# A change to a kernel

A Trainium2 kernel in raw Bass. Each change is traced through the code before it is run; then its result is given, and at the end why.

## The inputs

From the reference program:

~~~python
D_MODEL = 1024
BATCH = 1
SEQ = 256
DEPTH = 1
DEC_BATCH = 8
DEC_SEQ = 1
PAST_LEN = 2048
PAGE_SIZE = 128
BRANCH_W = D_MODEL // 2
SWA_HEAD_DIM = 64
SWA_HEADS = BRANCH_W // SWA_HEAD_DIM
SWA_KV_HEADS = 2
WINDOW = 128
SWA_BLOCK = 128
GDN_HEAD_DIM = 128
GDN_HEADS = BRANCH_W // GDN_HEAD_DIM
CONV_WIDTH = 4
GDN_CHUNK = 64
MEM_LEN = 256
MEM_HEADS = 4
MEM_HEAD_DIM = BRANCH_W // MEM_HEADS
N_BRANCH = 3
N_EXPERTS = 32
TOP_K = 4
D_FF = D_MODEL
SWIGLU_LIMIT = 7.0
SWIGLU_ALPHA = 1.702
MOE_BLOCK = 128
EPS = 1e-6
SWA_Q_W = SWA_HEADS * SWA_HEAD_DIM
SWA_KV_W = SWA_KV_HEADS * SWA_HEAD_DIM
GDN_W = GDN_HEADS * GDN_HEAD_DIM
GDN_CONV_W = 3 * GDN_W
MEM_W = MEM_HEADS * MEM_HEAD_DIM
GATE_W = N_BRANCH * D_MODEL
IN_SPLITS = (SWA_Q_W, SWA_KV_W, SWA_KV_W, GDN_W, GDN_W, GDN_W, GDN_W, GDN_HEADS, GDN_HEADS, MEM_W, GATE_W)
IN_WIDTH = sum(IN_SPLITS)
IN_OFFSETS = tuple(int(o) for o in np.cumsum(IN_SPLITS)[:-1])
kernel_name = 'hybrid_swa_gdn_mem_moe_step'
~~~

The reference program's inputs, by name, type and shape:

~~~text
x_prompt: float32 [1, 256, 1024]
x_sample: float32 [8, 1, 1024]
cache_swa_k: float32 [1, 8, 128, 2, 64]
cache_swa_v: float32 [1, 8, 128, 2, 64]
state_gdn: float32 [1, 8, 4, 128, 128]
state_conv: float32 [1, 8, 3, 1536]
cache_mem_k: float32 [1, 8, 256, 4, 128]
cache_mem_v: float32 [1, 8, 256, 4, 128]
mem_prompt: float32 [1, 256, 1024]
ln1_gain: float32 [1, 1024]
w_in: float32 [1, 1024, 6408]
q_norm_swa: float32 [1, 64]
k_norm_swa: float32 [1, 64]
swa_sinks: float32 [1, 8]
conv_w: float32 [1, 4, 1536]
a_log: float32 [1, 4]
dt_bias: float32 [1, 4]
gdn_norm: float32 [1, 128]
q_norm_mem: float32 [1, 128]
k_norm_mem: float32 [1, 128]
mem_norm: float32 [1, 1024]
w_mem_kv: float32 [1, 1024, 1024]
w_branch: float32 [1, 3, 512, 1024]
w_out: float32 [1, 1024, 1024]
ln2_gain: float32 [1, 1024]
w_router: float32 [1, 1024, 32]
b_router: float32 [1, 32]
w_mlp1: float32 [1, 32, 1024, 2048]
b_mlp1: float32 [1, 32, 2048]
w_mlp2: float32 [1, 32, 1024, 1024]
b_mlp2: float32 [1, 32, 1024]
~~~

## The kernel

This version passes the check below. Parts that the changes do not touch are left out, as marked.

~~~python
from contextlib import ExitStack
import concourse.bass as bass
from concourse import mybir
F32 = mybir.dt.float32
BF16 = mybir.dt.bfloat16
I32 = mybir.dt.int32
U32 = mybir.dt.uint32
ALU = mybir.AluOpType
ACT = mybir.ActivationFunctionType
AX = mybir.AxisListType.X
P = 128
D = 1024
# ... lines 13 to 62 left out
CHAINS = {
# ... lines 64 to 72 left out
    "pe_memory": [("ms_q_ps", 1), ("ms_qb", 8), ("ms_rows", 1), ("ms_pT_ps", 1), ("ms_o_ps", 8), ("ms_oT", 2)],
# ... lines 74 to 97 left out
def build_program(nc, ctx, A, O):
# ... lines 99 to 104 left out
    def sem(name):
        if name not in where:
            return handle(name)
        chain, i = where[name]
        signalled[name] = signalled.get(name, 0) + 1
        for before_it, count in CHAINS[chain][:i]:
            assert signalled.get(before_it, 0) == count, (name, before_it)
        assert signalled[name] <= CHAINS[chain][i][1], name
        return handle(chain)
# ... lines 114 to 125 left out
    arena = ctx.enter_context(nc.sbuf_tensor("arena", [P, ARENA], F32))
# ... lines 127 to 135 left out
    ident, ones, tri_strict = take(P), take(P), take(P)
# ... lines 137 to 191 left out
    B = [ctx.enter_context(nc.psum_tensor(f"bank{i}", [P, 512], F32)) for i in range(8)]
# ... lines 193 to 323 left out
    pick8 = grid(Kn_flat, P)
    q_nat8 = cols(Vm_flat, 0, 512)
# ... lines 326 to 375 left out
    def bc(v, n):
        return v.unsqueeze(len(v.shape)).broadcast_to([*v.shape, n])
# ... lines 378 to 454 left out
    def _(pool):
        def step(ins):
            link(pool, "pool_step", ins)
        step(pool.memset(arena[:, 0:3 * P], 1.0))
        step(pool.affine_select(out=ident, in_=ident, compare_op=ALU.is_equal, fill=0.0, base=0,
# ... lines 460 to 462 left out
        step(pool.affine_select(out=tri_incl, in_=tri_incl, compare_op=ALU.is_ge, fill=0.0, base=0,
                                pattern=[[1, P]], channel_multiplier=-1))
        step(pool.affine_select(out=tri_strict, in_=tri_strict, compare_op=ALU.is_gt, fill=0.0, base=0,
                                pattern=[[1, P]], channel_multiplier=-1))
        d16 = diag16.rearrange("p (a b) -> p a b", b=16)
        step(pool.affine_select(out=d16, in_=d16, compare_op=ALU.is_ge, fill=0.0, base=0,
                                pattern=[[-16, 8], [0, 16]], channel_multiplier=1))
        step(pool.affine_select(out=d16, in_=d16, compare_op=ALU.is_ge, fill=0.0, base=15,
                                pattern=[[16, 8], [0, 16]], channel_multiplier=-1))
        b64 = blk64.rearrange("p (a b) -> p a b", b=64)
        step(pool.affine_select(out=b64, in_=b64, compare_op=ALU.is_ge, fill=0.0, base=0,
                                pattern=[[-64, 2], [0, 64]], channel_multiplier=1))
# ... lines 475 to 479 left out
        step(pool.affine_select(out=neg_dist[:, 0:P], in_=neg_dist[:, 0:P], compare_op=ALU.is_ge, fill=NEG, base=0,
                                pattern=[[-1, P]], channel_multiplier=1))
        step(pool.affine_select(out=neg_dist[:, P:3 * P], in_=neg_dist[:, P:3 * P], compare_op=ALU.is_ge, fill=NEG,
                                base=P, pattern=[[-1, 2 * P]], channel_multiplier=1))
        step(pool.affine_select(out=neg_dist[:, P:3 * P], in_=neg_dist[:, P:3 * P], compare_op=ALU.is_ge, fill=NEG,
                                base=0, pattern=[[1, 2 * P]], channel_multiplier=-1))
# ... lines 486 to 542 left out
    def _(pe):
        def mm(out, lhsT, rhs, start=True, stop=True):
            return nc.tensor.matmul(out, lhsT, rhs, start=start, stop=stop, skip_group_check=True)
        def tr(out, in_):
            n = in_.shape[0]
            return nc.tensor.transpose(out, in_, ident[0:n, 0:n])
# ... lines 549 to 567 left out
        for c, (a, n) in enumerate(TOK):
            ins = mm(B[4][:, a:a + n], rs_col[0:n, c:c + 1].broadcast_to([n, P]), ident[0:n, 0:n])
        ins.then_inc(sem("rs_b"), 1)
        def turn_mem():
            pe.wait_ge(*at("mem_landed", 16))
            pe.wait_ge(*at("rsm_inv", 1))
            for c in range(2):
                ins = mm(B[4][:, P * c:P * c + P], rs_col[:, 3 + c:4 + c].broadcast_to([P, P]), ident)
# ... lines 576 to 594 left out
        def late(n, after=None, blocks=range(KD), scores=None):
# ... lines 596 to 751 left out
        late(14, after=10, blocks=range(0, 2))
# ... lines 753 to 774 left out
        late(16, after=14)
        pe.wait_ge(*at("ss_p", 1))
        mm(B[3][:, 0:64], ss_pb[0:64, :], ident[0:64, 0:64])
# ... lines 778 to 793 left out
        for c in range(2):
            for h in range(H_G):
                ins = mm(B[3 + c][:, P * h:P * h + P], beta_n[:, c, h:h + 1].broadcast_to([P, P]), ident)
# ... lines 797 to 828 left out
                for h in range(H_G):
                    m = 4 * c + h
                    out = bank[:, P * h:P * h + P]
                    ins = tr(out, inv[a][:, m, :]) if kind == "turn" else mm(out, inv[a][:, m, :], inv[b][:, m, :])
                ins.then_inc(sem("inv_ps"), 1)
            if s == 0:
                pe.wait_ge(*at("gd_kdec", 2))
                late(17)
            else:
                n, q = 18 + (s - 1) // 4, (s - 1) % 4
                late(n, after=n - 2 if n > 18 else None, blocks=range(2 * q, 2 * q + 2))
        for c in range(2):
            pe.wait_ge(*at(*inverse_out(len(INVERSE) - 1, c)))
        pe.wait_ge(*at("gd_vbeta", 2))
        def per_head(bank, left, right, name, **kw):
            for h in range(H_G):
                ins = mm(bank[:, P * h:P * h + P], left(h), right(h), **kw)
            if name:
                ins.then_inc(sem(name), 1)
        pe.wait_ge(*at("late_out", 23))
        T_inv = inv[3]
        per_head(B[1], lambda h: T_inv[:, h, :], lambda h: v_beta[:, h, :], "gd_v0")
        late(23, blocks=range(0, 2))
        pe.wait_ge(*at("gd_v0_evac", 1))
        per_head(B[2], lambda h: k_dec[:, h, :], lambda h: v_new[:, h, :], "gd_s1")
        per_head(B[3], lambda h: v_new[:, h, :], lambda h: intra[:, h, :], "gd_o0")
        late(23, blocks=range(2, 4))
        pe.wait_ge(*at("gd_s1_evac", 1))
        per_head(B[4], lambda h: cv[:, 4 + h, P:2 * P], lambda h: s_one[:, h, :], "gd_ks")
        late(23, blocks=range(4, 6))
        pe.wait_ge(*at("gd_r", 1))
        per_head(B[1], lambda h: T_inv[:, 4 + h, :], lambda h: r_new[:, h, :], "gd_v1")
        late(23, blocks=range(6, 8))
        pe.wait_ge(*at("gd_v1_evac", 1))
        for h in range(H_G):
            mm(B[5][:, P * h:P * h + P], s_one[:, h, :], q_dec[:, h, :], stop=False)
            ins = mm(B[5][:, P * h:P * h + P], v_new[:, h, :], intra[:, 4 + h, :], start=False)
        ins.then_inc(sem("gd_o1"), 1)
        per_head(B[2], lambda h: k_dec[:, 4 + h, :], lambda h: v_new[:, h, :], "gd_s2")
        stay_awake(B[0], 3, T)
        pe.wait_ge(*at("gdn_state_ready", 1))
        pe.wait_ge(*at("gs_kq", 1))
        for i in range(32):
            if i % 16 == 0:
                has_landed(pe, PC_STATE + i // 16)
            g, j = i % 4, i // 4
            ins = mm(B[j // 4][32 * g:32 * g + 32, P * (j % 4):P * (j % 4) + P], gs[:, 2 * i:2 * i + 32],
                     slot(PC_STATE + i // 16)[:, P * (i % 16):P * (i % 16) + P])
        ins.then_inc(sem("gs_ps"), 1)
        mm(B[2][:, 0:32], ones, gs_qk)
        mm(B[2][:, 32:96], ones[0:8, :], gs_dg[0:8, :]).then_inc(sem("gs_sums"), 1)
        late(24)
        pe.wait_ge(*at("gs_half_dve", 1))
        pe.wait_ge(*at("gs_half_act", 1))
        for j in range(8):
            ins = tr(B[5 + j // 4][:, P * (j % 4):P * (j % 4) + P], gs_by_row[:, P * j:P * j + P])
        ins.then_inc(sem("gs_back"), 1)
        late(25, after=24)
        pe.wait_ge(*at("gs_v", 1))
        tr(B[2][:, 0:P], vn_copies)
        tr(B[2][:, P:2 * P], k_copies).then_inc(sem("gs_rows"), 1)
        late(26, after=25)
        pe.wait_ge(*at("late_out", 24))
        for j in range(8):
            t, g = j // 4, j % 4
            if g == 0:
                pe.wait_ge(*at("gs_mask", t + 1))
            if j == 7:
                late(27, after=26, blocks=range(0, 4))
                pe.wait_ge(*at("gs_state_ready", 1))
            mm(B[OUTER_BANKS[j]][:, :], gs_nat[32 * g:32 * g + 32, P:2 * P],
               vn_mask[t][32 * g:32 * g + 32, :, :].rearrange("p a b -> p (a b)")).then_inc(sem("gs_outer"), 1)
        late(27, after=26, blocks=range(4, 8))
        pe.wait_ge(*at("gs_state_ready", 8))
        for h in range(H_M):
            ins = tr(B[0][0:NB, P * h:P * h + P], qm[:, h, 2 * P:T])
        ins.then_inc(sem("ms_q_ps"), 1)
        norm_sums(3, ones, sq3)
        pe.wait_ge(*at("hn_rt", 21))
        pe.wait_ge(*at("ms_q", 1))
# ... lines 909 to 915 stand in the diff
        pe.wait_ge(*at("late_out", 28))
        pe.wait_ge(*at("ms_s", 4))
        pe.wait_ge(*at("ms_s_act", 4))
        for c in range(2):
            ins = tr(B[0][0:32, P * c:P * c + P], ms_T[:, 32 * c:32 * c + 32])
        ins.then_inc(sem("ms_rows"), 1)
        branch(1, [2, 3])
        pe.wait_ge(*at("ms_p", 1))
        for c in range(2):
            ins = tr(B[1][:, 32 * c:32 * c + 32], ms[0:32, P * c:P * c + P])
        ins.then_inc(sem("ms_pT_ps"), 1)
        branch(1, [4])
        pe.wait_ge(*at("ms_pT", 1))
        for b in range(NB):
            i = PC_MV + b // 2
            has_landed(pe, i)
            v = grid(slot(i), 512)
            for c in range(2):
                ins = mm(B[2 + b // 4][32 * (b % 4):32 * (b % 4) + 32, :], ms_pT[:, 32 * c:32 * c + 32],
                         v[:, 2 * (b % 2) + c, :], start=(c == 0), stop=(c == 1))
            ins.then_inc(sem("ms_o_ps"), 1)
        branch(1, [5])
        for j in range(2):
            pe.wait_ge(*at("ms_o_evac", j + 1))
            for h in range(H_M):
                ins = tr(B[j][:, P * h:P * h + P], ms_pv[:, j, P * h:P * h + P])
            ins.then_inc(sem("ms_oT"), 1)
        branch(1, [6, 7])
        pe.wait_ge(*at("ms_done", 1))
        branch(2)
        def router_round(i):
            pe.wait_ge(*at("x1", 4 * i + 4))
            for k in range(4 * i, 4 * i + 4):
                g = 32 * (k % 4)
                ins = mm(B[5][g:g + 32, 0:T], w_rt[:, k, :], xT[:, k, :], start=(i == 0), stop=(i == 1))
            ins.then_inc(sem("lg_ps"), 1)
        def square_round(i):
            pe.wait_ge(*at("ln_sq", 4 * i + 6))
            for k in range(4 * i, 4 * i + 4):
                g = 32 * (k % 4)
                ins = mm(B[6][g:g + 32, 0:T], ones[:, 0:32], G[:, k, :], start=(i == 0), stop=(i == 1))
            ins.then_inc(sem("sq_ps"), 1)
        def rows_of_h2(c, j):
            a, n = TOK[c]
            pe.wait_ge(*at("gain_x", 4 * j + 4))
            for k in range(4):
                ins = tr(B[H2_BANKS[c][j]][0:n, P * k:P * k + P], hT[:, 4 * j + k, a:a + n])
            ins.then_inc(sem("h2_nat_ps"), 1)
        pe.wait_ge(*at("merged", 24))
        for d in range(8):
            i = PC_OUT + d // 2
            has_landed(pe, i)
            w = grid(slot(i), 256)
            if d >= 4:
                pe.wait_ge(*at("x1", d - 3))
            for k in range(KD):
                ins = mm(B[d % 4][:, 0:T], w[:, k, P * (d % 2):P * (d % 2) + P], mT[:, k, :], start=(k == 0), stop=(k == KD - 1))
            ins.then_inc(sem("out_ps"), 1)
        pe.wait_ge(*at("wrt_ready", 1))
        router_round(0)
        pe.wait_ge(*at("x1", 8))
        router_round(1)
        square_round(0)
        square_round(1)
        rows_of_h2(0, 0)
        rows_of_h2(0, 1)
        pe.wait_ge(*at("lgT", 1))
        pe.wait_ge(*at("sqT", 1))
        for c, (a, n) in enumerate(TOK):
            mm(B[4][0:n, 64 * c + 32:64 * c + 33], sqT[:, a:a + n], fold[:, 0:1])
            ins = mm(B[4][0:n, 64 * c:64 * c + 32], lgT[:, a:a + n], fold)
        ins.then_inc(sem("lg_nat"), 1)
        rows_of_h2(1, 0)
        rows_of_h2(1, 1)
        rows_of_h2(2, 0)
        rows_of_h2(2, 1)
        stay_awake(B[5], 2)
        pe.wait_ge(*at("sel", 1))
        for c, (a, n) in enumerate(TOK):
            for i in range(c):
# ... lines 996 to 1148 left out
        def turn_x(c, half):
            a, n = TOK[c]
            for i in range(4):
                mm(OB[half][c][0:n, P * i:P * i + P], xT[:, 4 * half + i, a:a + n], ident, start=(i == 0), stop=False)
# ... lines 1153 to 1178 left out
        def step(ins):
            link(act, "act_step", ins)
# ... lines 1181 to 1280 left out
        step(fn(gt1, gt1, ACT.Ln, bias=1.0))
# ... lines 1282 to 1491 left out
    def _(dve):
        v = nc.vector
        def step(ins):
            link(dve, "dve_step", ins)
# ... lines 1496 to 1533 left out
        for g in range(4):
            for t in range(2):
                a = 36 * g + 16 * t
                v.tensor_copy(own_item[32 * g:32 * g + 32, 4 * t:4 * t + 4], ident[32 * g:32 * g + 32, a:a + 4])
            v.tensor_copy(fold[32 * g:32 * g + 32, :], ident[32 * g:32 * g + 32, 32 * g:32 * g + 32])
# ... lines 1539 to 1549 left out
        v.tensor_tensor(w_rt, w_rt, bc(colp[:, LN2:LN2 + 8], 32), ALU.mult).then_inc(sem("wrt_ready"), 1)
# ... lines 1551 to 1556 left out
        step(v.tensor_tensor(kn8, kn8, bc(stat[:, 8:16], P), ALU.mult))
# ... lines 1558 to 1612 left out
        v.tensor_tensor(mm_s, mm_s, bc(stat[:, 16:24], NP_TOK), ALU.mult).then_inc(sem("mm_p"), 1)
# ... lines 1614 to 1641 left out
        v.tensor_tensor(sw_s3[:, :, 0:P], sw_s3[:, :, 0:P], bc(stat[:, 32:40], P), ALU.mult)
        v.tensor_tensor(sw_s3[:, :, P:3 * P], sw_s3[:, :, P:3 * P], bc(stat[:, 40:48], 2 * P),
# ... lines 1644 to 1654 left out
        v.tensor_tensor(ss_prod3, q_bd3, bc(qsk[:, 4, NP_TOK:T], 8), ALU.mult).then_inc(sem("ss_q"), 1)
# ... lines 1656 to 1674 left out
        step(v.tensor_tensor(ss_o3, grid(B[3][:, 0:64], 8), bc(vsT[:, NP_TOK:T], 8), ALU.mult))
# ... lines 1676 to 1712 left out
        for s, (kind, a, b, what) in enumerate(INVERSE):
            for c in range(1 if what[0] == "copy" else 2):
# ... lines 1715 to 1718 left out
                if what[0] == "parts":
# ... lines 1720 to 1722 left out
                    step(v.tensor_tensor(inv[3][:, g4, :], mid(ident, 4), inv[1][:, g4, :], ALU.subtract))
                    ins = v.tensor_tensor(inv[0][:, g4, :], inv[0][:, g4, :], mid(diag16, 4), ALU.mult)
                elif what[0] == "copy":
                    ins = v.tensor_copy(inv_flat[what[1]][:, own], ps)
                elif what[0] == "add":
                    ins = v.tensor_tensor(inv_flat[what[1]][:, own], inv_flat[what[1]][:, own], ps, ALU.add)
                else:
                    ins = v.tensor_tensor(inv_flat[what[1]][:, own], inv_flat[what[1]][:, own], ps, ALU.subtract)
                ins.then_inc(sem("inv"), 1)
        dve.wait_ge(*at("gd_s1", 1))
        v.tensor_copy(s_one.rearrange("p k n -> p (k n)"), B[2][:, :]).then_inc(sem("gd_s1_evac"), 1)
        dve.wait_ge(*at("gd_o0", 1))
        v.tensor_copy(oT[:, 4:8, 0:P], grid(B[3][:, :], P))
        dve.wait_ge(*at("gd_ks", 1))
        dve.wait_ge(*at("gd_vbeta", 2))
        for h in range(H_G):
            ins = v.scalar_tensor_tensor(r_new[:, h, :], B[4][:, P * h:P * h + P], g_sm[:, 44 + h:45 + h], v_beta[:, 4 + h, :],
                                         ALU.mult, ALU.add)
        ins.then_inc(sem("gd_r"), 1)
        dve.wait_ge(*at("gd_o1", 1))
        step(v.tensor_copy(oT[:, 4:8, P:2 * P], grid(B[5][:, :], P)))
        dve.wait_ge(*at("gd_s2", 1))
        for h in range(H_G):
            ins = v.scalar_tensor_tensor(s_one[:, h, :], s_one[:, h, :], g_sm[:, 28 + h:29 + h], B[2][:, P * h:P * h + P],
                                         ALU.mult, ALU.add)
        ins.then_inc(sem("gdn_state_ready"), 1)
        def by_bh(u):
            return u.rearrange("p h b -> p b h")
        kq4 = gs_kq.rearrange("p (b h) c -> p b h c", h=4)
        ks_, qs_ = cv[:, 4:8, NP_TOK:T], cv[:, 0:4, NP_TOK:T]
        bh = lambda u: u.rearrange("p (b h) -> p b h", h=4)
        dve.wait_ge(*at("gdn_state_ready", 1))
        v.tensor_copy(kq4[:, :, :, 0], by_bh(ks_))
        v.tensor_copy(kq4[:, :, :, 1], by_bh(qs_))
        v.tensor_tensor(bh(gs_qk), by_bh(ks_), by_bh(qs_), ALU.mult)
        dve.wait_ge(*at("gd_v1", 1))
        dg = gs_dg[0:8, :].rearrange("p (s b h) -> p s b h", s=2, h=4)
        v.tensor_tensor(dg[:, 0], bc(ident[0:8, 0:8], 4), mid(beta_n[0:8, 2, :], 8), ALU.mult)
        dve.wait_ge(*at("gs_eg", 1))
        v.tensor_tensor(dg[:, 1], bc(ident[0:8, 0:8], 4), mid(gt1[0:8, 2, :], 8), ALU.mult).then_inc(sem("gs_kq"), 1)
        dve.wait_ge(*at("gs_ps", 1))
        v.tensor_copy(gs_by_row[:, 0:512], B[0][:, :]).then_inc(sem("gs_half_dve"), 1)
        dve.wait_ge(*at("gs_sums", 1))
        step(v.tensor_copy(gs_bc, B[2][:, 0:96]))
        dve.wait_ge(*at("gs_back", 1))
        for j in range(2):
            ins = v.tensor_copy(gs_sq[:, 16 * j:16 * j + 16, :].rearrange("p (j g) c -> p j g c", g=4),
                                B[5 + j][:, :].rearrange("p (j g x) -> p j g x", g=4, x=32)[:, :, :, 0:2])
        step(ins)
        sq = gs_sq
        step(v.tensor_tensor(gs_t, sq[:, :, 0], gs_bc[:, 64:96], ALU.mult))
        step(v.tensor_tensor(bh(gs_t), by_bh(cv[:, 8:12, NP_TOK:T]), bh(gs_t), ALU.subtract))
        step(v.tensor_tensor(gs_vn, gs_t, gs_bc[:, 32:64], ALU.mult))
        step(v.tensor_tensor(gs_bc[:, 0:32], gs_bc[:, 0:32], gs_vn, ALU.mult))
        step(v.tensor_tensor(gs_qk, sq[:, :, 1], gs_bc[:, 64:96], ALU.mult))
        v.tensor_tensor(by_bh(oT[:, 4:8, NP_TOK:T]), bh(gs_qk), bh(gs_bc[:, 0:32]), ALU.add)
        v.tensor_copy(grid(vn_copies, 32), mid(gs_vn, 4))
        v.tensor_copy(grid(k_copies, 32), gs_kq[:, :, 0].unsqueeze(1).broadcast_to([P, 4, 32])).then_inc(sem("gs_v"), 1)
        for j in range(2):
            i = PC_STATE + j
            has_landed(dve, i)
            v.tensor_tensor(s_out3[:, 16 * j:16 * j + 16, :], grid(slot(i), P), bc(gs_bc[:, 64 + 16 * j:80 + 16 * j], P),
                            ALU.mult).then_inc(sem("state_used"), 1)
        dve.wait_ge(*at("gs_rows", 1))
        step(v.tensor_copy(gs_nat, B[2][:, 0:2 * P]))
        for t in range(2):
            v.tensor_tensor(vn_mask[t], mid(gs_nat[:, 0:P], 4), bc(own_item[:, 4 * t:4 * t + 4], P),
                            ALU.mult).then_inc(sem("gs_mask"), 1)
        for j in range(8):
            dve.wait_ge(*at("gs_outer", j + 1))
            dst = s_out[:, 512 * j:512 * j + 512]
            v.tensor_tensor(dst, dst, B[OUTER_BANKS[j]][:, :], ALU.add).then_inc(sem("gs_state_ready"), 1)
        def merge(j, chunks=range(8)):
            n = BRANCHES[j]
            for d in chunks:
                dve.wait_ge(*at("branch", 8 * j + d + 1))
                ps = B[4 + d % 4][:, 0:T]
                if j == 0:
                    v.tensor_tensor(mT[:, d, :], ps, gates[:, 8 * n + d, :], ALU.mult).then_inc(sem("merged"), 1)
                else:
# ... lines 1803 to 1809 stand in the diff
        for b in range(NB):
            i = PC_MK + b // 2
            has_landed(dve, i)
            dve.wait_ge(*at("ms_qb", b + 1))
            if b >= 3 and b % 2:
                dve.wait_ge(*at("ms_s_act", b // 2))
            kb = grid(slot(i)[:, 1024 * (b % 2):1024 * (b % 2) + 1024], 512)
            prod = mk_prod[b % 2]
            v.tensor_tensor(prod.rearrange("p (c h) d -> p c (h d)", c=2), kb, mid(B[1 + b % 2][:, :], 2),
                            ALU.mult).then_inc(sem("ms_mul"), 1)
            if b % 2 == 0:
                dve.wait_ge(*at("ms_mul", b + 1))
                v.reduce_sum(ms_T4[:, :, b, :], prod.rearrange("p (c h) d -> p c h d", c=2), AX).then_inc(sem("ms_s"), 1)
            if b == 0:
                dve.wait_ge(*at("gates", 1))
            merge(0, [b])
            if b % 2 == 0:
                dve.wait_ge(*at("ms_s", b // 2 + 1))
            if b == 3:
                norm_scale(3, lambda i: oT[:, 4 + i, :], lambda i: column(C_GDN))
                dve.wait_ge(*at("hn_done", 21))
                v.tensor_tensor(oT_flat[:, 4 * T:8 * T], oT_flat[:, 4 * T:8 * T], zT_flat, ALU.mult).then_inc(sem("o_ready"), 1)
        dve.wait_ge(*at("ms_rows", 1))
        step(v.tensor_copy(ms[0:32, :], B[0][0:32, 0:256]))
        step(v.tensor_reduce(stat[0:32, 0:1], ms[0:32, :], AX, ALU.max))
        v.tensor_scalar(stat[0:32, 1:2], stat[0:32, 0:1], -(HD_M ** -0.5), None, ALU.mult).then_inc(sem("ms_m"), 1)
        dve.wait_ge(*at("gates", 2))
        merge(1, [0])
        dve.wait_ge(*at("ms_e", 1))
        step(v.reciprocal(stat[0:32, 2:3], stat[0:32, 2:3]))
        v.tensor_scalar(ms[0:32, :], ms[0:32, :], stat[0:32, 2:3], None, ALU.mult).then_inc(sem("ms_p"), 1)
        merge(1, [1])
        dve.wait_ge(*at("ms_pT_ps", 1))
        v.tensor_copy(ms_pT, B[1][:, 0:64]).then_inc(sem("ms_pT"), 1)
        merge(1, [2, 3, 4])
        for j in range(2):
            dve.wait_ge(*at("ms_oT", j + 1))
            for h in range(H_M):
                a = P * h + 16 * j + h
                ins = v.tensor_copy(oT[:, 8 + h, NP_TOK + 4 * j:NP_TOK + 4 * j + 4], B[j][:, a:a + 109:36])
        ins.then_inc(sem("ms_done"), 1)
        merge(1, range(5, 8))
        dve.wait_ge(*at("gates", 3))
        merge(2)
        for d in range(8):
            dve.wait_ge(*at("out_ps", d + 1))
            v.tensor_tensor(xT[:, d, :], xT[:, d, :], B[d % 4][:, 0:T], ALU.add).then_inc(sem("x1"), 1)
        step(v.memset(lg_n, 0.0))
        v.memset(top_flat, 0.0)
        step(v.memset(top_i, 0))
        dve.wait_ge(*at("gdn_stored", 1))
        dve.wait_ge(*at("sq_ps", 2))
        v.tensor_copy(sqT, B[6][:, 0:T]).then_inc(sem("sqT"), 1)
        dve.wait_ge(*at("rs_root", 1))
        v.reciprocal(rs_n[:, 0:2], rs_n[:, 0:2])
        v.reciprocal(rs_n[0:NB, 2:3], rs_n[0:NB, 2:3]).then_inc(sem("rs_ready"), 1)
        dve.wait_ge(*at("rs_ready", 1))
        for c, (a, n) in enumerate(TOK):
            ins = v.scalar_tensor_tensor(lg_n[0:n, c, :], B[4][0:n, 64 * c:64 * c + 32], rs_n[0:n, c:c + 1], brow_b[0:n, :],
                                         ALU.mult, ALU.add)
        step(ins)
        for c, (a, n) in enumerate(TOK):
            ins = v.max(top_v[0:n, c, :], lg_n[0:n, c, :])
        step(ins)
        for c, (a, n) in enumerate(TOK):
            v.max_index(top_i[0:n, c, :], top_v[0:n, c, :], lg_n[0:n, c, :])
        v.tensor_tensor(top_p, top_v[:, :, 0:4], top_v[:, :, 0:1].broadcast_to([P, 3, 4]), ALU.subtract).then_inc(sem("top"), 1)
        dve.wait_ge(*at("top", 1))
        step(v.tensor_copy(top_f, top_i))
        step(v.tensor_tensor(hot4, iota32.unsqueeze(1).unsqueeze(1).broadcast_to([P, 3, 4, 32]), bc(top_f[:, :, 0:4], 32), ALU.is_equal))
        v.tensor_reduce(sel_n, hot4.rearrange("p c k e -> p c e k"), AX, ALU.add).then_inc(sem("sel"), 1)
        dve.wait_ge(*at("top_e", 1))
        dve.wait_ge(*at("moe_ready", 1))
        step(v.tensor_reduce(top_s, top_p, AX, ALU.add))
        step(v.reciprocal(top_s, top_s))
        step(v.tensor_tensor(top_p, top_p, bc(top_s, 4), ALU.mult))
        step(v.tensor_tensor(hot4, hot4, bc(top_p, 32), ALU.mult))
        v.tensor_reduce(gate_n, hot4.rearrange("p c k e -> p c e k"), AX, ALU.add).then_inc(sem("gate_ready"), 1)
        dve.wait_ge(*at("rank", 1))
        v.scalar_tensor_tensor(pos_n[:, 0:2, :], grid(B[5][:, 0:64], 32), 1.0, sel_n[:, 0:2, :], ALU.add, ALU.mult)
# ... lines 1890 to 1925 left out
        def activate(pair, u, half, b1):
# ... lines 1927 to 1930 left out
            v.tensor_tensor(grid(t, BLK), grid(B[2 + half][:, :], BLK), bc(own, BLK), ALU.add).then_inc(sem("e_step"), 1)
# ... lines 1932 to 2027 left out
~~~

## The check

Each version is built for the chip and then run in the instruction-level simulator with its race detector on. The run must end, and the outputs must be finite and agree with the reference within bounds. A version can fail by a data race, a semaphore race, a deadlock, NaN or inf, wrong values, a read of memory that it has not written, or a refusal by the build. The simulator fills memory that was never written with NaN and refuses most reads of bytes that still belong to an earlier tile. The race detector takes semaphore waits and drains, with what follows from them, as order. Queue order serves between TensorE's matmuls and transposes, except in the row-tile case below; on another engine it does not order a compute instruction's write after an earlier compute instruction's read, whatever the distance. It also counts as data races, when nothing orders them, two engines on one PSUM bank and 32-partition quadrant, reads included; two matmuls from different row tiles of one tiling mode into one bank and quadrant; and two Pool instructions in which different Q7 cores both read or both write the same 16 partitions, the cores being counted from each operand's start partition. A wait on an engine's compute instruction covers its earlier compute instructions. Most reads of SBUF or PSUM bytes last written under another tensor's name are refused, padding included.

## Change 1, to the kernel above

~~~diff
--- before.py
+++ after.py
@@ -909,7 +909,7 @@
         for b in range(NB):
             if b >= 2:
                 pe.wait_ge(*at("ms_mul", b - 1))
-            mm(B[1 + b % 2][:, :], pick8[0:8, b, :], q_nat8[0:8, :]).then_inc(sem("ms_qb"), 1)
+            mm(B[1 + b % 2][:, :], pick8[:, b, :], q_nat8).then_inc(sem("ms_qb"), 1)
             branch(0, [b])
         pe.wait_ge(*at("o_ready", 1))
         branch(1, [0, 1])
@@ -1803,7 +1803,8 @@
                     step(v.tensor_tensor(mtmp[:, d % 2, :], ps, gates[:, 8 * n + d, :], ALU.mult))
                     v.tensor_tensor(mT[:, d, :], mT[:, d, :], mtmp[:, d % 2, :], ALU.add).then_inc(sem("merged"), 1)
         dve.wait_ge(*at("gd_s2", 1))
-        v.tensor_copy(pick8[0:8, :, :], bc(ident[0:8, 0:8], P))
+        step(v.memset(q_nat8, 0.0))
+        v.tensor_copy(pick8, bc(ident[:, 0:8], P))
         dve.wait_ge(*at("ms_q_ps", 1))
         v.tensor_copy(q_nat8[0:8, :], B[0][0:8, :]).then_inc(sem("ms_q"), 1)
         ms_T4 = ms_T.rearrange("p (c b h) -> p c b h", c=2, h=4)
~~~

### Trace

1. The diff, hunk by hunk.
 - PE, `ms_qb` loop: `pick8[0:8, b, :]` and `q_nat8[0:8, :]` become `pick8[:, b, :]` and `q_nat8`. Outputs stay `B[1]` and `B[2]`; semaphores are unchanged.
 - DVE: a new `step(v.memset(q_nat8, 0.0))` after `wait_ge(*at("gd_s2", 1))`. The `pick8` copy widens to 128 partitions, from `bc(ident[:, 0:8], P)`. The copy into `q_nat8[0:8, :]` and its `ms_q` increment stay.

2. Shapes. `pick8 = grid(Kn_flat, P)` accepted an [8, 8, 128] source on `pick8[0:8, :, :]`, so it is [128, 8, 128]. `q_nat8 = cols(Vm_flat, 0, 512)` is 512 columns wide. `ident` is one of three `take(P)` blocks, so `ident[:, 0:8]` is [128, 8] and broadcasts to [128, 8, 128]. The matmul takes lhsT [128, 128] and rhs [128, 512], giving [128, 512] fp32. That is 2 KiB, one bank, within the limit the Trainium skill's PSUM page gives. DVE memset and copy in SBUF are legal.

3. Do the values change? For b = 0, `pick8[p, 0, m] = ident[p, 0]`: one on partition 0, zero elsewhere. The product is `q_nat8[0, :]` on every output row. For b = 4 it is row 4, for b = 7 row 7. Partitions 8 to 127 contribute zero times zero. The added terms are exact zeros.

4. Is any byte of the new contraction unwritten, or NaN? `pick8` is written in full by the copy. `q_nat8` is written in full by the memset, then rows 0 to 7 from `B[0][0:8, :]`, which the transposes before `ms_q_ps` filled for four heads of 128 columns. Both writes use the same names the matmul reads. No uninitialised zero-times-NaN term remains.

5. Order of the two overlapping DVE writes. The VectorE page of the Trainium skill warns that its drain does not make dependent accesses safe without a semaphore. The memset is wrapped in `step`, which calls `link(dve, "dve_step", ins)`. The body of `link` is left out. Printed uses such as reciprocal followed by a multiply on its result show `step` standing for a completed dependency. The memset is therefore finished before the rows are overwritten.

6. Order towards PE. `ms_q` is incremented by the later `q_nat8` copy; the `pick8` copy precedes it on DVE, and the check counts a wait on an instruction as covering earlier ones. PE runs `pe.wait_ge(*at("ms_q", 1))` before the loop, so memset, `pick8` and rows are all ordered before b = 0.

7. Does the memset, placed before the `ms_q_ps` wait, hit an earlier reader of `Vm_flat`? Formerly this range was first written after `ms_q_ps`. Before it, DVE has waited on `gs_outer` 8, and PE issued the last of those matmuls after `gs_mask` 2, `gs_rows` and `gs_back`. That covers DVE work through both `vn_mask` products and PE reads through the last outer product. Only the later `s_out` additions lie outside; PE waits `gs_state_ready` 1 before the last outer product, so additions 2 to 8 remain. Could `s_out` overlap `q_nat8`? Rows 0 to 7 were already overwritten here in the passing version, while the state's storing is waited on only later as `gdn_stored`; such an overlap would have destroyed output. The aliases of `Vm_flat` themselves are in left-out lines.

8. Could `qm`, read by the `ms_q_ps` transposes, share these columns? The old wait ordered that read; the new memset precedes it. The names point to separate memory-query and memory-value buffers, but the allocation is not printed. Nothing printed shows an overlap. `sq3` is read by `norm_sums` after `ms_q_ps`, unordered with the old row copy, so it is outside this range.

9. Widened partitions 8 to 127. Readers of full-height tenants were already ordered against rows 0 to 7 for `pick8`, whose position is unchanged. A tenant confined to higher partitions is not shown.

10. Banks and hangs. `B[1]` is reused at b = 2 after `ms_mul` 1, and at b = 7 `B[2]` after `ms_mul` 6, as before. A full-height matmul brings no second row tile. The memset waits for nothing later, and PE reaches `ms_q_ps` independently, so no cycle arises. One extra `dve_step` is counted through `link`.

11. Forecast: the change adds exact zeros and should pass. The riskiest access is the early full-height memset of `q_nat8`; `gs_outer` 8 orders the printed earlier tenants. The residual doubt is a race on an unseen alias of `Vm_flat`.

Verdict before the run: it passes the check (chance of passing: 83 in 100).

### Result

The version passed the check. It also gave the right result on a Trainium2 chip.

## Why change 1 passed

A near version failed with a data race:

~~~text
RaceCondition: Single-core race (core 0)
WRITE(arena) without proper synchronization with prior op WRITE(arena) which is DVE instruction #368, but this WRITE is only synchronized with DVE instructions through #367.
Prior Instruction I-4618 : DVE Memset wait:S[pe_delta]>=62 out=[dt.float32@arena_set+20142:[[28632, 128], [1, 512]]] mode=Const constant=0 
Current Instruction I-4621 : DVE TensorCopy wait:S[pe_memory]>=1 out=[dt.float32@arena_set+20142:[[28632, 8], [1, 512]]] in=[dt.float32@bank0_set:[[512, 8], [1, 512]]]  update:S[dve_memory]++1
~~~

From that version to this one:

~~~diff
--- before.py
+++ after.py
@@ -1804,5 +1804,5 @@
                     v.tensor_tensor(mT[:, d, :], mT[:, d, :], mtmp[:, d % 2, :], ALU.add).then_inc(sem("merged"), 1)
         dve.wait_ge(*at("gd_s2", 1))
-        v.memset(q_nat8, 0.0)
+        step(v.memset(q_nat8, 0.0))
         v.tensor_copy(pick8, bc(ident[:, 0:8], P))
         dve.wait_ge(*at("ms_q_ps", 1))
~~~

The change makes two DVE writes overlap: the memset fills `q_nat8` on 128 partitions, then `v.tensor_copy(q_nat8[0:8, :], B[0][0:8, :])` rewrites rows 0 to 7. `step(v.memset(q_nat8, 0.0))` keeps them in order.

The near version differs only in lacking `step`. Its message names the pair: I-4618, a Memset on 128 partitions by 512 elements at `arena_set+20142`, and I-4621, a TensorCopy on 8 partitions at the same start. The copy waited only on `pe_memory`, and was synchronized with DVE instructions through #367, one short of the memset, #368. So `ms_q_ps` orders the copy after PE's transposes, not after DVE's own memset. With `step` the run is clean. The body of `link` is not printed; that it orders the next DVE instructions after the memset is inferred from this pair of runs.

The deciding rule comes from the message: queue order on DVE did not count as order between two writes. The VectorE page agrees in kind, measuring stale same-engine read-after-write without a semaphore; it gives no write-after-write case.

The values hold because `ident[:, 0:8]` is zero on partitions 8 to 127 and the memset zeroes `q_nat8` there, so the wider contraction adds zeros.

The trace in hindsight. Step 5 decided it: it found the overlapping pair and named `step` as the closing line. It rested on the left-out body of `link`; the two runs bear it out.

The waits in step 10 stand when recounted: the code waits for `ms_mul` at `b - 1`, so b = 2 waits for 1 and b = 7 waits for 6. 

Steps 7, 8 and 9 rested on unprinted aliases of `Vm_flat` and `Kn_flat`. The pass settles them for the checker: no unordered earlier tenant was met by the earlier memset or the added partitions. The last step ranked that alias riskiest; the near run shows the memset and row copy were the place that broke.

To carry over. When a full-height memset is added before a partial overwrite of the same buffer on the Vector engine, check that something orders the two writes on that engine; a wait on another engine's semaphore, as `ms_q_ps` here, need not cover the memset.
